# A change to a kernel

A Trainium2 kernel in Tile. Each change is traced through the code before it is run; then its result is given, and at the end why.

## The inputs

From the reference program:

~~~python
D_MODEL = 2048
BATCH = 1
SEQ = 512
DEPTH = 1
HEAD_DIM = 128
N_HEADS = D_MODEL // HEAD_DIM
N_HEADS_A = N_HEADS // 2
N_HEADS_B = N_HEADS - N_HEADS_A
WIDTH_A = N_HEADS_A * HEAD_DIM
WIDTH_B = N_HEADS_B * HEAD_DIM
DIL_CONFIGS = ((128, 1), (512, 4), (2048, 16))
DIL_BLOCK = 128
NSA_KV_GROUPS = 2
NSA_HPG = N_HEADS_B // NSA_KV_GROUPS
KV_WIDTH_B = NSA_KV_GROUPS * HEAD_DIM
CMP_BLOCK = 32
CMP_STRIDE = 16
CMP_HIDDEN = 2 * HEAD_DIM
SEL_BLOCK = 64
SEL_TOP_N = 16
SEL_FORCED_LOCAL = 2
SEL_Q_CHUNK = 64
FORCE_BONUS = 1.0e3
WIN_SIZE = 512
WIN_BLOCK = 128
N_GATES = 3
FFN_HIDDEN = -(-(8 * D_MODEL) // (3 * 256)) * 256
RMS_EPS = 1e-6
NEG_INF = -1e30
COL_SIZES = (WIDTH_A, WIDTH_A, WIDTH_A,
             WIDTH_B,
             KV_WIDTH_B, KV_WIDTH_B,
             KV_WIDTH_B, KV_WIDTH_B,
             KV_WIDTH_B, KV_WIDTH_B,
             N_HEADS_B * N_GATES)
P_IN = sum(COL_SIZES)
kernel_name = "hybrid_dilated_nsa_swiglu_block"
def setup_inputs(seed: int = 0) -> dict:
    key = jax.random.key(seed)
    ks = jax.random.split(key, 20)
    f32 = jnp.float32
    nrm = lambda k, shape, fan_in: jax.random.normal(k, shape, f32) * (fan_in ** -0.5)
    gain = lambda k, shape: 1.0 + 0.02 * jax.random.normal(k, shape, f32)
    return {
        "x": jax.random.normal(ks[0], (BATCH, SEQ, D_MODEL), f32),
        "norm1_g": gain(ks[1], (DEPTH, D_MODEL)),
        "w_in": nrm(ks[2], (DEPTH, D_MODEL, P_IN), D_MODEL),
        "cmp_pe_k": 0.1 * jax.random.normal(ks[3], (DEPTH, CMP_BLOCK, HEAD_DIM), f32),
        "cmp_w1_k": nrm(ks[4], (DEPTH, CMP_BLOCK * HEAD_DIM, CMP_HIDDEN), CMP_BLOCK * HEAD_DIM),
        "cmp_w2_k": nrm(ks[5], (DEPTH, CMP_HIDDEN, HEAD_DIM), CMP_HIDDEN),
        "cmp_pe_v": 0.1 * jax.random.normal(ks[6], (DEPTH, CMP_BLOCK, HEAD_DIM), f32),
        "cmp_w1_v": nrm(ks[7], (DEPTH, CMP_BLOCK * HEAD_DIM, CMP_HIDDEN), CMP_BLOCK * HEAD_DIM),
        "cmp_w2_v": nrm(ks[8], (DEPTH, CMP_HIDDEN, HEAD_DIM), CMP_HIDDEN),
        "grp_norm_a": gain(ks[9], (DEPTH, WIDTH_A)),
        "grp_norm_b": gain(ks[10], (DEPTH, WIDTH_B)),
        "w_out": nrm(ks[11], (DEPTH, WIDTH_A + WIDTH_B, D_MODEL), WIDTH_A + WIDTH_B),
        "norm2_g": gain(ks[12], (DEPTH, D_MODEL)),
        "w_gate": nrm(ks[13], (DEPTH, D_MODEL, FFN_HIDDEN), D_MODEL),
        "w_up": nrm(ks[14], (DEPTH, D_MODEL, FFN_HIDDEN), D_MODEL),
        "w_down": nrm(ks[15], (DEPTH, FFN_HIDDEN, D_MODEL), FFN_HIDDEN),
        "final_g": gain(ks[16], (D_MODEL,)),
    }
def setup_inputs(seed=0):
    import zlib
    import numpy as np
    out = dict(_drawn_inputs(seed))
    spreads = {}
    factors = {'norm1_g': 2.71,
     'cmp_pe_k': 8.0,
     'grp_norm_a': 15.389,
     'grp_norm_b': 15.802,
     'norm2_g': 5.2,
     'final_g': 8.433,
     'cmp_pe_v': 3.109}
    for name, (base, spread) in spreads.items():
        noise = np.random.default_rng([zlib.crc32(name.encode()), seed]).standard_normal(out[name].shape)
        drawn = base * np.exp(spread * noise) if base else spread * noise
        out[name] = __import__('jax').numpy.asarray(drawn.astype(out[name].dtype))
    for name, factor in factors.items():
        out[name] = (out[name] * factor).astype(out[name].dtype)
    return out
~~~

## The kernel

This version passes the check below. Parts that the changes do not touch are left out, as marked.

~~~python
import math
from collections import deque
from contextlib import ExitStack
import numpy as np
import concourse.bass as bass
import concourse.tile as tile
from concourse import mybir
from concourse._compat import with_exitstack
F32 = mybir.dt.float32
F32R = mybir.dt.float32r
AF = mybir.ActivationFunctionType
OP = mybir.AluOpType
S = 512
D = 2048
KB = D // 128
HD = 128
NH = 8
FF = 5632
FB = FF // 128
PH = 4
NPH = FB // PH
PASS2 = tuple(8 * b + a for a in range(8) for b in range(2))
EPS = 1e-6
BIG = 1e30
TWO = 1
AHEAD = (1, 2)
CLOSE = (1, 2, 3, 4)
OFF_QA, OFF_KA, OFF_VA, OFF_QB = 0, 1024, 2048, 3072
OFF_KC, OFF_VC, OFF_KS, OFF_VS, OFF_KW, OFF_VW, OFF_G = 4096, 4352, 4608, 4864, 5120, 5376, 5632
SM_G1, SM_G2, SM_GF, SM_GA, SM_GB, SM_PK, SM_PV = 0, 16, 32, 48, 56, 64, 96
NSM = 128
NCMP = 31
MH, ML, WH, WL = 32, 32, 16, 16
W1_AFTER = {"ks": (0, 0), "kw": (3, 3), "vs": (3, 3), "vw": (2, 2)}
def plan():
# ... lines 36 to 51 left out
    for half in (1, 0):
        p += [("out", nb, half) for nb in (range(KB) if half else PASS2)]
    p += [("quad", f, q) for f in range(FB) for q in range(4)]
    return p
IN_OFF = {"ks": OFF_KS, "kw": OFF_KW, "vs": OFF_VS, "vw": OFF_VW, "qb": OFF_QB, "qa": OFF_QA,
          "ka": OFF_KA, "va": OFF_VA}
@with_exitstack
def block_kernel(ctx: ExitStack, tc: tile.TileContext, xt, wst, wdn, smalls, wg, w2c, bias, ident_in, out):
    nc = tc.nc
    ctx.enter_context(tc.manual_schedule())
    units = plan()
    pe, act, dve, pool_e, sp = nc.tensor, nc.scalar, nc.vector, nc.gpsimd, nc.sync
    base = ctx.enter_context(tc.tile_pool(name="base", bufs=1))
    wp = ctx.enter_context(tc.tile_pool(name="wp", bufs=1))
    ps = ctx.enter_context(tc.tile_pool(name="ps", bufs=1, space=bass.MemoryType.PSUM))
    def placed(pool, n, at, **kw):
        return pool.tile([128, n + 64], F32R, **kw)[:, at:at + n]
    sm = base.tile([128, NSM], F32, name="sm")
    ident = base.tile([128, 128], F32, name="ident")
    ones = base.tile([128, 128], F32, name="ones")
    slot = {x: base.tile([128, KB * S + 64], F32R, name="a" + x) for x in "hl"}
    ah = slot["h"][:, MH:MH + KB * S].rearrange("p (a b) -> p a b", b=S)
    al = slot["l"][:, ML:ML + KB * S].rearrange("p (a b) -> p a b", b=S)
    dve.memset(ones, 1.0)
    act.activation(ident[:, :1], ones[:, :1], AF.Copy)
    warm = ps.tile([128, 512], F32, tag="misc", name="warm")
    for _ in range(12):
        pe.matmul(warm[:, :128], ones, ones, start=True, stop=True)
    raws = {}
    state = {"dma": 0, "split": 0}
    LA = 4
    def load_to(n):
        while state["dma"] < min(n, len(units)):
            u = state["dma"]
            t = wp.tile([128, 1024], F32, tag="raw", name="raw", bufs=LA)
            for k in range(2 if u < TWO else 1):
                c = slice(512 * k, 512 * k + 512) if u < TWO else slice(0, 1024)
                sp.dma_start(t[:, c], wst[u][:, c])
            raws[u] = t
            state["dma"] += 1
    late = {}
    jobs = []
    todo_b = deque()
    lag = deque()
    def wsplit(even):
        return (placed(wp, 512, MH if even else WH, tag="wh", name="wh", bufs=5),
                placed(wp, 512, ML if even else WL, tag="wl", name="wl", bufs=5))
    class Job:
        def __init__(self, src, prep=None, post=None, load=None, dst=None, even=False):
            self.src, self.prep, self.post, self.load, self.dst, self.even = src, prep, post, load, dst, even
        def first(self):
            if self.load:
                self.load()
            if self.prep:
                self.prep()
            self.h, self.l = self.dst() if self.dst else wsplit(self.even)
            act.activation(self.h, self.src(), AF.Copy)
        def second(self):
            dve.tensor_tensor(self.l, self.src(), self.h.bitcast(F32), op=OP.subtract)
            if self.post:
                self.post()
    def half_of(u, k):
        return lambda: raws[u][:, 512 * k:512 * k + 512]
    for u, d in enumerate(units):
        if d[0] != "quad":
            for k in range(2):
                jobs.append(Job(half_of(u, k), load=lambda u=u: load_to(u + 1), even=True))
    n_plain = len(jobs)
    total = n_plain + 14 * FB + KB * NPH
    def split_to(n):
        while state["split"] < min(n + 1, len(jobs)):
            i = state["split"]
            jobs[i].first()
            if i:
                jobs[i - 1].second()
            state["split"] += 1
            if state["split"] == total:
                jobs[i].second()
    def mm3(o, wh, wl, mh, ml, start, stop):
        pe.matmul(o, wh, mh, start=start, stop=False)
        pe.matmul(o, wh, ml, start=False, stop=False)
        pe.matmul(o, wl, mh, start=False, stop=stop)
    pos = {"half": 0}
    side_hook = [lambda: None]
    def next_half():
        i = pos["half"]
        pos["half"] += 1
        split_to(i + (AHEAD[i] if i < len(AHEAD) else 3 if i < len(jobs) - KB - 1 else 4))
        if i < n_plain:
            load_to(i // 2 + LA)
        while lag and lag[0][0] <= i:
            lag.popleft()[1]()
        j = jobs[i]
        return j.h, j.l
    def later(n, f):
        i = len(lag)
        while i and lag[i - 1][0] > pos["half"] + n:
            i -= 1
        lag.insert(i, (pos["half"] + n, f))
    def flush():
        while lag:
            lag.popleft()[1]()
    def run_unit(subs):
        for k in range(0, len(subs), 4):
            h, l = next_half()
            for s in range(4):
                o, mh, ml, st, sp_ = subs[k + s]
                mm3(o, h[:, 128 * s:128 * s + 128], l[:, 128 * s:128 * s + 128], mh, ml, st, sp_)
                if s % 2:
                    side_hook[0]()
    class Rsqrt:
        def __init__(self, cols, width, eps=None):
            nt = len(cols)
            p = ps.tile([128, 512], F32, tag="misc", name="prs")
# ... lines 166 to 168 left out
            rs = base.tile([128, 8, 8], F32, tag="rs", name="rs", bufs=2)
            self.v, self.y, self.z = v, y, z = rs[:, 0, :nt], rs[:, 1, :nt], rs[:, 2, :nt]
            if eps is None:
                dve.tensor_scalar(v, p[:, :32 * nt:32], 1.0 / width, EPS, op0=OP.mult, op1=OP.add)
            else:
                dve.scalar_tensor_tensor(v, p[:, :32 * nt:32], 1.0 / width, eps, op0=OP.mult, op1=OP.add)
            act.activation(y, v, AF.Sqrt)
            dve.reciprocal(y, y)
            dve.scalar_tensor_tensor(z, y, -0.5, v, op0=OP.mult, op1=OP.mult)
            dve.tensor_tensor(z, z, y, op=OP.mult)
            dve.scalar_tensor_tensor(y, z, 1.5, y, op0=OP.add, op1=OP.mult)
        def invert(self):
            dve.tensor_tensor(self.z, self.v, self.y, op=OP.mult)
            dve.tensor_scalar(self.v, self.v, EPS, None, op0=OP.mult)
    class Spread:
        def __init__(self, col):
            self.n = col.shape[-1]
            self.r = base.tile([128, 512], F32, tag="r", name="r", bufs=1)
            for t in range(self.n):
                dve.tensor_scalar(self.r[:, 128 * t:128 * t + 128], ident, col[:, t:t + 1], None, op0=OP.mult)
        def __call__(self, copy=True, tag="misc", bufs=1):
            pb = ps.tile([128, 512], F32, tag=tag, name="prb", bufs=bufs)
            for t in range(self.n):
                c = slice(128 * t, 128 * t + 128)
                pe.matmul(pb[:, c], ones, self.r[:, c], start=True, stop=True)
            if not copy:
                return pb
            act.activation(self.r[:, :128 * self.n], pb[:, :128 * self.n], AF.Copy)
            return self.r
    def tokens(*accs):
        return [[a[:, 128 * t:128 * t + 128] for a in accs] for t in range(accs[0].shape[-1] // 128)]
    def split_act(i, src, gain):
        act.activation(ah[:, i, :], src, AF.Copy, scale=gain)
        dve.scalar_tensor_tensor(al[:, i, :], src, gain, ah[:, i, :].bitcast(F32), op0=OP.mult,
                                 op1=OP.subtract)
    attn = ExitStack()
    ap_ = attn.enter_context(tc.tile_pool(name="attn", bufs=1))
    osb = ap_.tile([128, KB, S], F32, name="osb")
    gates = ap_.tile([128, 4, 32], F32, name="gates")[:, :, :24]
    kc = ap_.tile([128, 64], F32, name="kc")
    acc = ap_.tile([128, 2, S], F32, name="acc")
    cmp_ = ExitStack()
    cp = cmp_.enter_context(tc.tile_pool(name="cmp", bufs=1))
    kvs = cp.tile([128, 2, 2, 16, 2, 2, 32], F32R, name="kvs")
    wgt = cp.tile([128, KB, 24], F32, name="wgt")
    wgs = cp.tile([128, KB, 2, 24], F32R, name="wgs")
# ... lines 215 to 218 left out
    def tmp(name="tmp"):
        return ap_.tile([128, S], F32, tag="tmp", name=name, bufs=3)
    sp.dma_start(sm, smalls)
    xc = {}
    def load_x(k):
        t = tmp("xc")
        sp.dma_start(t, xt[k])
        xc[k] = t
    load_x(0)
    load_to(1)
    load_x(1)
    pc = [ps.tile([128, 512], F32, tag=t, name="pc", bufs=2) for t in ("proj", "proj", "sc", "sc")]
    def square(k, x):
        t = acc[:, 0, :] if k == 0 else cp.tile([128, S], F32, tag="ku", name="xsq", bufs=2)
        act.activation(t, x, AF.Square)
        if k:
            dve.tensor_tensor(acc[:, 0, :], acc[:, 0, :], t, op=OP.add)
    for k in range(KB):
        x = xc.pop(k)
        split_act(k, x, sm[:, SM_G1 + k:SM_G1 + k + 1])
        later(0 if k < KB - 1 else -1, lambda k=k, x=x: square(k, x))
        if k + 2 < KB:
            load_x(k + 2)
# ... lines 242 to 246 left out
    flush()
    act.activation(wgs[:, :, 0, :], wgt, AF.Copy)
    dve.tensor_tensor(wgs[:, :, 1, :], wgt, wgs[:, :, 0, :].bitcast(F32), op=OP.subtract)
    split_to(pos["half"] + 4)
    r1 = Rsqrt(tokens(acc[:, 0, :]), D)
    pg = ps.tile([128, 512], F32, tag="o", name="pg")
# ... lines 253 to 259 left out
    def kv_low():
        if pend:
            l, u, h = pend.pop()
            dve.tensor_tensor(l, u, h.bitcast(F32), op=OP.subtract)
    def kv_part(s, g, v):
        if not v:
            kv_src[0] = tmp()
            dve.tensor_tensor(kv_src[0], pc[2 * s + g], r1, op=OP.mult)
        tv = kv_src[0].rearrange("p (c i) -> p i c", i=16)
        c = (SM_PK, SM_PV)[s] + 16 * v
        u = cp.tile([128, S], F32, tag="ku", name="ku", bufs=2)
        uv = u.rearrange("p (i c) -> p i c", i=16)
        n = 32 - v
        if v:
            pool_e.memset(uv[:, :, 31:], 0.0)
        dve.tensor_tensor(uv[:, :, :n], tv[:, :, v:], sm[:, c:c + 16, None].to_broadcast([128, 16, n]), op=OP.add)
        h, l = (kvs[:, s, v, :, i, g, :] for i in range(2))
        act.activation(h, uv, AF.Copy)
        kv_low()
        pend.append((l, uv, h))
# ... lines 280 to 284 left out
    def task():
        (tasks.popleft() if tasks else kv_low)()
    side_hook[0] = task
    def gates_out():
        t = tmp()
        dve.tensor_tensor(t[:48, :], pg[:48, :], r1[:48, :], op=OP.mult)
        p = ps.tile([128, 4, 128], F32, tag="misc", name="pgt")
        for b in range(4):
            pe.transpose(p[:, b, :48], t[:48, 128 * b:128 * b + 128], ident[:48, :48])
        act.activation(gates, p[:, :, :24], AF.Copy)
        dve.tensor_tensor(gates, gates, p[:, :, 24:48], op=OP.add)
        act.activation(gates, gates, AF.Sigmoid)
    hid = {}
    def w1_unit(n):
        s, i = divmod(n, 8)
        if n == 0:
            hid[0] = ps.tile([128, 512], F32, tag="t", name="phid", bufs=2)
            hid[1] = ps.tile([128, 512], F32, tag="t", name="phid", bufs=2)
# ... lines 303 to 312 left out
        if i == 7:
            act.activation(hids[:, s, :], p[:, :256], AF.Copy)
    def compressed(s):
        pt = ps.tile([128, 512], F32, tag="misc", name="phidt")
# ... lines 317 to 330 left out
        p2 = ps.tile([128, 512], F32, tag="misc", name="pcmp")
# ... lines 332 to 335 left out
        else:
            for g in range(2):
# ... lines 338 to 340 left out
                v = et_h[:, 7 + 3 * g, :]
                act.activation(v[:96], p2[:96, 128 * g:128 * g + 128], AF.Copy)
                dve.tensor_tensor(v[32:64], p2[32:64, 128 * g:128 * g + 128], v[32:64].bitcast(F32), op=OP.subtract)
    comp = [compressed(0), compressed(1)]
    def in_unit(p, half):
        run_unit([(p, ah[:, 8 * half + k, :], al[:, 8 * half + k, :], half == 0 and k == 0,
                   half == 1 and k == 7) for k in range(8)])
    def kvq(tag):
        return ap_ if tag[1] in "sw" else late["pool"]
    def evac(p, tag, scale=None, keep=False):
        t = tmp()
        if scale is None:
            dve.tensor_tensor(t, p, r1, op=OP.mult)
        else:
            dve.scalar_tensor_tensor(t, p, scale, r1, op0=OP.mult, op1=OP.mult)
        ph, pl = (MH, ML) if tag[0] == "k" else (WH, WL)
        h = placed(kvq(tag), S, ph, tag=tag + "h", name=tag + "h")
        l = placed(kvq(tag), S, pl, tag=tag + "l", name=tag + "l")
        act.activation(h, t, AF.Copy)
        dve.tensor_tensor(l, t, h.bitcast(F32), op=OP.subtract)
        return (h, l, t) if keep else (h, l)
    def evac_v(p):
        t = tmp()
        dve.tensor_tensor(t, p, r1, op=OP.mult)
        return t
    def v_turn(t, tag):
        p = ps.tile([128, 512], F32, tag="misc", name="pv")
        for b in range(4):
            pe.transpose(p[:, 128 * b:128 * b + 128], t[:, 128 * b:128 * b + 128], ident)
        h = placed(kvq(tag), S, WH, tag=tag + "h", name=tag + "h")
        l = placed(kvq(tag), S, WL, tag=tag + "l", name=tag + "l")
        act.activation(h, p, AF.Copy)
        dve.tensor_tensor(l, p, h.bitcast(F32), op=OP.subtract)
        return (h, l)
    SCALE = -1.0 / math.sqrt(HD)
    def load_bias(i):
        b = late["pool"].tile([128, 640], F32, tag="bias", name="bias", bufs=2)
        sp.dma_start(b, bias[i])
        return b
    class Att:
        def __init__(self, kind, q, k, v, bias_t, gate, o, first, last, done=None):
            self.kind, self.q, self.k, self.v, self.bias = kind, q, k, v, bias_t
            self.gate, self.o, self.first, self.last, self.done = gate, o, first, last, done
            self.e = {}
            self.s_steps = [self.cmp_s] if kind == "cmp" else [lambda: self.s([3]), lambda: self.s([2]),
                                                               lambda: self.s([1, 0])]
            self.t_steps = [self.cmp_t, self.cmp_pv] if kind == "cmp" else [
                lambda: self.t([3]), lambda: self.t([2]), lambda: self.t([1, 0]), self.pv]
        def scale_rows(self, e, den, t, guard):
            if guard:
                dve.tensor_scalar(den, den, 1e-30, None, op0=OP.max)
            dve.reciprocal(den, den)
            if self.gate is None:
                dve.tensor_scalar(e, e, den, None, op0=OP.mult)
            else:
                dve.tensor_scalar(e, e, den, gates[:, t, self.gate:self.gate + 1], op0=OP.mult, op1=OP.mult)
        def s(self, tiles):
            p = ps.tile([128, 512], F32, tag="sc", name="psc", bufs=2)
            e = late["pool"].tile([128, 128 * sum(t + 1 for t in tiles)], F32, tag=f"e{tiles[0]}", name="e")
            st = late["pool"].tile([128, 4], F32, tag="st", name="st", bufs=4)
# ... lines 401 to 421 left out
        def t(self, tiles):
            p = ps.tile([128, 512], F32, tag="t", name="pt", bufs=2)
# ... lines 424 to 437 left out
        def pv(self):
            vh, vl = self.v()
            if self.first:
                self.o["p"] = ps.tile([128, 512], F32, tag="o", name="po")
            p = self.o["p"]
            for b in range(4):
# ... lines 444 to 447 left out
                mm3(p[:, 128 * q0:512], vh[:, 128 * b:128 * b + 128], vl[:, 128 * b:128 * b + 128], mh, ml,
                    self.first and b == 0, self.last and b == 3)
            if self.last:
                self.done(p)
        def cmp_s(self):
            p = ps.tile([128, 512], F32, tag="sc", name="psc", bufs=2)
            e = late["pool"].tile([128, 4, 32], F32, tag="ec", name="ec")
            e3 = late["e3"]
            st = late["pool"].tile([128, 16], F32, tag="stc", name="stc", bufs=2)
# ... lines 457 to 459 left out
            for t in range(4):
                dve.tensor_tensor_reduce(e[:, t, :NCMP], p[:, 32 * t:32 * t + NCMP],
                                         self.bias[:, 512 + 32 * t:512 + 32 * t + NCMP], 1.0, 1e29, OP.add,
                                         OP.min, st[:, t:t + 1])
                act.activation(e[:, t, :NCMP], e[:, t, :NCMP], AF.Exp, bias=st[:, t:t + 1], scale=-1.0,
                               accum_out=st[:, 4 + t:5 + t])
            dve.tensor_scalar(st[:, 4:8], st[:, 4:8], 1e-30, None, op0=OP.max)
# ... lines 467 to 471 left out
        def cmp_t(self):
            p = ps.tile([128, 512], F32, tag="t", name="pt", bufs=2)
            for t in range(4):
                pe.transpose(p[:96, 128 * t:128 * t + 128], late["e3"][:, t, :, :], ident)
            src = p.rearrange("p (b q) -> p b q", q=128)
            act.activation(et_h[:96, 0:4, :], src[:96], AF.Copy)
            dve.tensor_tensor(et_h[64:96, 0:4, :], src[64:96], et_h[64:96, 0:4, :].bitcast(F32), op=OP.subtract)
        def cmp_pv(self):
            self.o["p"] = ps.tile([128, 512], F32, tag="o", name="po")
            pe.matmul(self.o["p"], self.v(), et_h[:96, 0:4, :], start=True, stop=False)
# ... lines 482 to 484 left out
    SLACK = 2
    def step():
        now[0] += 1
        for _ in range(2):
            turn = cur["turn"]
            cur["turn"] ^= 1
            if turn == 0:
                if cur["t"] is None and cur["ready"] and cur["ready"][0][0] + SLACK < now[0]:
                    cur["t"] = cur["ready"].popleft()[1]
                    cur["ti"] = 0
                    cur["tat"] = -9
                a = cur["t"]
                if a is not None:
                    is_pv = cur["ti"] == len(a.t_steps) - 1
                    if is_pv and (cur["tat"] + SLACK > now[0] or (a.v is not None and not a.v.ready())):
                        continue
                    a.t_steps[cur["ti"]]()
# ... lines 502 to 506 left out
            else:
                if cur["s"] is None and queue and len(cur["ready"]) == 0:
                    if isinstance(queue[0], Att):
                        cur["s"] = queue.popleft()
# ... lines 511 to 514 left out
                a = cur["s"]
                if a is not None:
                    t = cur["t"]
                    if t is not None and t.kind != "cmp" and a.kind != "cmp" and cur["ti"] <= cur["si"]:
                        continue
                    a.s_steps[cur["si"]]()
# ... lines 521 to 526 left out
    def idle():
        return not queue and cur["s"] is None and cur["t"] is None and not cur["ready"]
    class V:
        def __init__(self, x=None):
            self.x = x
        def ready(self):
            return self.x is not None
        def __call__(self):
            return self.x
    first_acc = {0: True, 1: True}
    def head_done(i, grp):
        def f(p):
            act.activation(osb[:, i, :], p, AF.Copy)
            a = acc[:, grp, :]
            if first_acc[grp]:
                act.activation(a, p, AF.Square)
                first_acc[grp] = False
            else:
                t = tmp("osq")
                act.activation(t, p, AF.Square)
                pool_e.tensor_tensor(a, a, t, op=OP.add)
        return f
    def proj_block(upto=None):
        return ps.tile([128, 512], F32, tag="proj", name="pp", bufs=2)
    kv = {}
    n1 = 0
    def kv_group(g, w1):
        nonlocal n1
        for name in ("ks", "kw", "vs", "vw"):
            p = proj_block()
            for half in range(2):
                in_unit(p, half)
                if w1:
                    if name == "ks" and half == 0:
                        gates_out()
                    if W1_AFTER[name][half]:
                        while tasks or pend:
                            task()
                    for _ in range(W1_AFTER[name][half]):
# ... lines 566 to 577 left out
    late["pool"] = attn.enter_context(tc.tile_pool(name="attn2", bufs=1))
    et_h = placed(late["pool"], 13 * 128, MH, name="et_h").rearrange("p (a b) -> p a b", b=128)
    et_l = placed(late["pool"], 13 * 128, ML, name="et_l").rearrange("p (a b) -> p a b", b=128)
    late["e3"] = late["pool"].tile([128, 4, 3, 32], F32, name="ecs")
# ... lines 582 to 587 left out
    for j in range(NH):
# ... lines 589 to 613 left out
        for half in range(2):
            in_unit(p, half)
            if j == NH - 1 and half == 0:
                for i in range(8):
                    later(i // 2, lambda i=i: split_act(i, osb[:, 8 + i, :], sm[:, SM_GB + i:SM_GB + i + 1]))
        t = evac_v(p)
        queue.append(lambda t=t, v=v: setattr(v, "x", v_turn(t, "va")))
# ... lines 621 to 623 left out
    def load_dn():
        if dn_loads:
            k = dn_loads.popleft()
            dn[k] = wp.tile([128, 512], F32, tag="rawd", name="rawd", bufs=2)
            sp.dma_start(dn[k], wdn[k[0], k[1]])
    fin = []
    def load_fin(n):
        while len(fin) < min(n, KB // 2):
            k = 2 * len(fin)
            fin.append(wp.tile([128, 1024], F32, tag="raw", name="fin", bufs=LA))
            sp.dma_start(fin[-1].rearrange("p (n c) -> p n c", n=2), wdn[NPH - 1, k:k + 2].rearrange("n p c -> p n c"))
    def quad_jobs(f, order):
        u = base_u + 4 * f
        def q(i, k):
            return raws[u + i][:, 512 * k:512 * k + 512]
        def comb(o, a, b, op):
            return lambda: dve.tensor_tensor(o(), a(), b(), op=op)
        def nxt(i):
            return lambda: load_to(u + 4 + i + 1)
        r = {}
        for k in range(2):
            A11, A21, A22, A12 = (lambda i=i, k=k: q(i, k) for i in range(4))
            if f == 0:
                def s1(A11=A11, A21=A21, A22=A22):
                    comb(A11, A11, A21, OP.subtract)()
                    comb(A21, A21, A22, OP.add)()
                r["P1", k] = Job(A11, load=nxt(-1))
                r["P5", k] = Job(A21, prep=s1)
                r["P7", k] = Job(A11)
                r["P4", k] = Job(A22)
            else:
                r["P1", k] = Job(A11)
                r["P7", k] = Job(A11, prep=comb(A11, A11, A21, OP.subtract))
                r["P4", k] = Job(A22, post=comb(A21, A21, A22, OP.add))
                r["P5", k] = Job(A21)
            r["P6", k] = Job(A22, prep=comb(A22, A22, A11, OP.subtract))
            r["P2", k] = Job(A12)
            r["P3", k] = Job(A12, prep=comb(A12, A12, A22, OP.subtract))
        if f + 1 < FB:
            if f == 0:
                r["P6", 1].post = nxt(1)
                r["P3", 1].post = nxt(3)
            else:
                r["P6", 1].post = nxt(0)
                r["P5", 1].post = nxt(1)
                r["P3", 1].post = nxt(3)
        else:
            r["P6", 1].post = lambda: load_fin(1)
            r["P5", 1].post = lambda: load_fin(2)
            r["P3", 1].post = lambda: load_fin(LA)
        r["P1", 0].even = f in (1, 2) or f % 8 == 5
        return [r[p, k] for p in order for k in range(2)]
    ORDER0 = ("P1", "P5", "P2", "P7", "P4", "P6", "P3")
    ORDER = ("P1", "P7", "P4", "P6", "P5", "P2", "P3")
    def dn_job(p, nb):
        return Job(lambda: dn[p, nb], post=load_dn)
    def kept(nb):
        def f():
            t, n = ("", nb) if nb < 8 else ("B11" if nb < 12 else "T1", nb % 4)
            return tuple(slot[t + x][:, at + 512 * n:at + 512 * n + 512] for x, at in (("h", WH), ("l", WL)))
        return f
    sched = []
    for f in range(FB):
        qj = quad_jobs(f, ORDER if f else ORDER0)
        p = f // PH - 1
        nb = 0
        for i, name in enumerate(ORDER if f else ORDER0):
            sched.append(("q", f, name))
            jobs += qj[2 * i:2 * i + 2]
            if f and f % PH == 0 and i:
                for _ in range(3 if i < 5 else 4):
                    if nb < KB:
# ... lines 696 to 698 left out
    for nb in range(KB):
        jobs.append(Job(lambda nb=nb: fin[nb // 2][:, 512 * (nb % 2):512 * (nb % 2) + 512], dst=kept(nb),
                        post=(lambda nb=nb: load_fin(nb // 2 + LA + 1)) if nb % 2 else None))
    load_dn()
    load_dn()
    def out_unit(half, tag="proj"):
        p = ps.tile([128, 512], F32, tag=tag, name="pab", bufs=2)
        c = 8 - 8 * half
        run_unit([(p, ah[:, c + k, :], al[:, c + k, :], k == 0, k == 7) for k in range(8)])
        return p
    rest = {}
    def close_attention():
        side_hook[0] = lambda: None
        def norms():
            r = rest["r"] = Rsqrt(tokens(acc[:, 0, :]) + tokens(acc[:, 1, :]), NH * HD)
            r.invert()
        def turn_a():
            rest["a"] = Spread(rest["r"].z[:, :4])
        def turn_q():
            r = rest["r"]
            rest["a"] = rest["a"](False, "o")
            dve.tensor_tensor(r.z[:, 4:], r.y[:, 4:], r.z[:, :4], op=OP.mult)
            rest["q"] = Spread(r.z[:, 4:])
        def close():
            rest["q"] = rest["q"]()
            attn.close()
            ffn = rest["ffn"] = ctx.enter_context(tc.tile_pool(name="ffn", bufs=1))
            for name in ("B11", "T1", "B21", "T4"):
                for x in "hl":
                    slot[name + x] = ffn.tile([128, 2048 + 64], F32R, name=name + x)
                term[name] = tuple(slot[name + x][:, at:at + 2048].rearrange("p (a b) -> p a b", b=256)
                                   for x, at in (("h", MH), ("l", ML)))
            rest["hs"] = ffn.tile([128, KB, S], F32, name="hs")
            for nb in range(KB):
                sp.dma_start(rest["hs"][:, nb, :], xt[nb])
            for nb, p in pab:
                later(nb // 2, lambda nb=nb, p=p: add_b(nb, p))
        for i in range(8):
            later(i // 2, lambda i=i: split_act(8 + i, osb[:, i, :], sm[:, SM_GA + i:SM_GA + i + 1]))
        for n, f in zip(CLOSE, (norms, turn_a, turn_q, close)):
            later(n, f)
    def last_steps():
        step()
        if idle():
            close_attention()
    def add_b(nb, p):
        h = rest["hs"][:, nb, :]
        dve.tensor_tensor(h, h, rest["a"], op=OP.mult)
        dve.tensor_tensor(p, p, rest["q"], op=OP.mult)
        dve.tensor_tensor(h, h, p, op=OP.add)
    side_hook[0] = last_steps
    term = {}
    pab = []
    for nb in range(KB):
        while "hs" not in rest and (nb == 4 and not idle() or nb == 2 and (queue or cur["s"])):
            step()
        p = out_unit(1, ("proj", "sc", "t")[nb // 2 % 3])
        if "hs" in rest:
            later(0, lambda nb=nb, p=p: add_b(nb, p))
        else:
            pab.append((nb, p))
# ... lines 760 to 762 left out
    def ft(name="ft"):
        return ffn.tile([128, S], F32, tag="ft", name=name, bufs=2)
    sacc = ft("sacc")
    LO, HI = slice(0, 256), slice(256, 512)
    def gain2(nb):
        return sm[:, SM_G2 + nb:SM_G2 + nb + 1]
    def high(name, n, src, gain=1.0):
        act.activation(term[name][0][:, n, :], src, AF.Copy, scale=gain)
    def low(name, n, src, gain=None):
        h, l = (a[:, n, :] for a in term[name])
        if gain is None:
            dve.tensor_tensor(l, src, h.bitcast(F32), op=OP.subtract)
        else:
            dve.scalar_tensor_tensor(l, src, gain, h.bitcast(F32), op0=OP.mult, op1=OP.subtract)
    def terms(nb):
        h, k, n = hs[:, nb, :], hs[:, nb % 8, :], nb % 8
        g, gk = gain2(nb), gain2(nb % 8)
        sq = ps.tile([128, S], F32, tag="sc", name="sq", bufs=2)
        t = ps.tile([128, S], F32, tag="t", name="tm", bufs=2)
        def stt(o, a, b, op):
            dve.scalar_tensor_tensor(o, a, b, t[:, LO] if op != OP.bypass else t[:, HI], op0=OP.mult, op1=op)
        def sums():
            if nb:
                dve.tensor_tensor(sacc, sacc, sq, op=OP.add)
        def squares():
            act.activation(sq if nb else sacc, h, AF.Square)
        if nb < 8:
            def s1():
                dve.tensor_tensor(t[:, LO], h[:, HI], h[:, LO], op=OP.subtract)
                squares()
                high("B11", n, h[:, LO], g)
                high("T1", n, t[:, LO], g)
            def s2():
                sums()
                low("B11", n, h[:, LO], g)
                low("T1", n, t[:, LO], g)
            return [s1, s2]
        def s1():
            squares()
            act.activation(t[:, LO], k[:, HI], AF.Copy, scale=gk)
            high("B21", n, h[:, LO], g)
        def s2():
            dve.scalar_tensor_tensor(t[:, LO], h[:, HI], g, t[:, LO], op0=OP.mult, op1=OP.subtract)
            sums()
            low("B21", n, h[:, LO], g)
            high("T3", n, t[:, LO])
        def s3():
            dve.scalar_tensor_tensor(t[:, HI], k[:, LO], gk, t[:, LO], op0=OP.mult, op1=OP.add)
            low("T3", n, t[:, LO])
            high("T2", n, t[:, HI])
        def s4():
            dve.scalar_tensor_tensor(t[:, LO], h[:, LO], g, t[:, HI], op0=OP.mult, op1=OP.subtract)
            low("T2", n, t[:, HI])
            high("T4", n, t[:, LO])
        def s5():
            low("T4", n, t[:, LO])
        return [s1, s2, s3, s4, s5]
    for i in range(KB):
        nb = PASS2[i]
        p = out_unit(0)
        later(0, lambda nb=nb, p=p: dve.tensor_tensor(hs[:, nb, :], hs[:, nb, :], p, op=OP.add))
        for i, f in enumerate(terms(nb)):
            later(i + 1, f)
    for n in range(8):
        later(4 + n, lambda n=n: high("B22", n, hs[:, 8 + n, HI], gain2(8 + n)))
        later(5 + n, lambda n=n: low("B22", n, hs[:, 8 + n, HI], gain2(8 + n)))
    OPERAND = {"P1": "B11", "P2": "B21", "P3": "B22", "P4": "T4", "P5": "T1", "P6": "T2", "P7": "T3"}
    banks = {n: ps.tile([128, 512], F32, tag=t, name=n, bufs=2)
             for n, t in (("P1", "proj"), ("P7", "proj"), ("P4", "sc"), ("P6", "sc"), ("P3", "t"))}
    banks["P5"] = ps.tile([128, 512], F32, tag="o", name="P5")
    dbanks = {}
    st = {}
    def product(f, name):
        key = {"P2": "P1", "P3": "P5" if f else "P3"}.get(name, name)
        if key == name:
            st[key] = banks[name]
        p = st[key][:, :256]
        th, tl = term[OPERAND[name]]
        for k in range(2):
            h, l = next_half()
            for s in range(4):
                mm(p, h[:, 128 * s:128 * s + 128], l[:, 128 * s:128 * s + 128], th[:, 4 * k + s, :],
                   tl[:, 4 * k + s, :], key == name and k == 0 and s == 0, k == 1 and s == 3)
    def mm(o, wh, wl, mh, ml, start, stop):
        pe.matmul(o, wh, mh, start=start, stop=False, skip_group_check=True)
        pe.matmul(o, wh, ml, start=False, stop=False, skip_group_check=True)
        pe.matmul(o, wl, mh, start=False, stop=stop, skip_group_check=True)
    def finish(f, g, u, c):
        g, u = g[:, c], u[:, c]
        h, l = ah[:, 12 + f % PH, c], al[:, 12 + f % PH, c]
        act.activation(g, g, AF.Silu)
        def up():
            dve.tensor_tensor(u, u, g, op=OP.mult)
            act.activation(h, u, AF.Copy)
        n = 0 if c == LO else 1
        later(n, up)
        later(n + 1, lambda: dve.tensor_tensor(l, u, h.bitcast(F32), op=OP.subtract))
    def after(f, name):
        def x(k):
            return st[k][:, :256]
        def add(o, a, b):
            dve.tensor_tensor(o, a, b, op=OP.add)
        g, u = st.get("g"), st.get("u")
        if name == "P1":
            st["g"] = ft()
            st["u"] = ft() if f else None
            act.activation(st["g"][:, LO], x("P1"), AF.Copy)
        elif name == "P6":
            add(g[:, HI], g[:, LO], x("P6"))
            add(u[:, LO], g[:, HI], x("P7"))
            if not f:
                dve.tensor_tensor(g[:, LO], x("P1"), st["r2"][:, LO], op=OP.mult)
                add(u[:, HI], u[:, LO], x("P5"))
                add(u[:, LO], u[:, LO], x("P4"))
                add(g[:, HI], g[:, HI], x("P5"))
        elif name == "P5":
            add(u[:, HI], u[:, LO], x("P5"))
            add(u[:, LO], u[:, LO], x("P4"))
        elif name == "P2":
            dve.tensor_tensor(g[:, LO], x("P1"), st["r2"][:, LO], op=OP.mult)
            if f == FB - 1:
                finish(f, g, u, LO)
        elif name == "P3":
            add(g[:, HI], g[:, HI], x("P5" if f else "P3"))
            dve.tensor_tensor(g[:, HI], g[:, HI], st["r2"][:, HI], op=OP.mult)
            finish(f, g, u, HI if f == FB - 1 else slice(0, 512))
    def down(ph, nb):
        n = nb % (3 if ph else 2)
        if n not in dbanks:
            dbanks[n] = banks["P3"] if not n else (ps.tile([128, 512], F32, tag="t", name="pd", bufs=2) if n == 1 else
                                                ps.tile([128, 512], F32, tag="misc", name="pd"))
        p = dbanks[n]
        h, l = next_half()
        for i in range(PH):
            mm3(p, h[:, 128 * i:128 * i + 128], l[:, 128 * i:128 * i + 128], ah[:, 12 + i, :], al[:, 12 + i, :],
                i == 0, i == PH - 1)
        def add():
            if not ph:
                dve.tensor_tensor(hs[:, nb, :], hs[:, nb, :], st["inv"], op=OP.mult)
            dve.tensor_tensor(hs[:, nb, :], hs[:, nb, :], p, op=OP.add)
        later(1, add)
    for kind, a, b in sched:
        if kind == "d":
            down(a, b)
            continue
        f, name = a, b
        product(f, name)
        if f == 0:
            if name == "P7":
                r = st["rs2"] = Rsqrt(tokens(sacc), D, rab.v[:, :4])
                r.invert()
                dve.tensor_tensor(r.z, r.z, rab.y[:, :4], op=OP.mult)
            if name == "P6":
                st["inv"] = Spread(st["rs2"].z)(False)
                st["r2"] = Spread(st["rs2"].y)(tag="t", bufs=2)
                st["u"] = ft()
            if name in ("P1", "P6", "P3"):
                later(0 if name == "P1" else 1, lambda name=name: after(0, name))
        elif name in ("P1", "P6", "P5", "P2", "P3"):
            later({(FB - 1, "P2"): 0, (FB - 1, "P3"): 3}.get((f, name), 1), lambda f=f, name=name: after(f, name))
    def last():
        todo = deque()
        sacc = ft("sacc")
        sqt = ft("sqt")
        eps = st["rs2"].v
        w = {}
        sq = deque()
        def scaled(r, nb, n, th):
            h = hs[:, nb:nb + n, (LO, HI)[th]]
            dve.tensor_tensor(h, h, r[:, None, :256].to_broadcast([128, n, 256]), op=OP.mult)
            sp.dma_start(out[th, :, nb:nb + n, :], h)
        def square(nb, th):
            c = (LO, HI)[th]
            h = hs[:, nb, c]
            if nb == 0:
                act.activation(sacc[:, c], h, AF.Square)
            else:
                t = sqt[:, (LO, HI)[nb % 2]]
                act.activation(t, h, AF.Square)
                if nb < KB - 1:
                    (dve if nb > 12 else pool_e).tensor_tensor(sacc[:, c], sacc[:, c], t, op=OP.add)
            act.activation(h, h, AF.Copy, scale=sm[:, SM_GF + nb:SM_GF + nb + 1])
        r = None
        for th in range(2):
            c = (LO, HI)[th]
            for nb in range(KB):
                p = ps.tile([128, 512], F32, tag=("proj", "sc", "t")[nb % 3], name="pl", bufs=2)
                if not th:
                    w[nb] = next_half()
                wh, wl = w[nb]
                for i in range(PH):
                    mm3(p[:, :256], wh[:, 128 * i:128 * i + 128], wl[:, 128 * i:128 * i + 128],
                        ah[:, 12 + i, c], al[:, 12 + i, c], i == 0, i == PH - 1)
                if th and nb == 3:
                    r = Rsqrt(tokens(sacc[:, LO], sqt[:, HI]), D, eps[:, :2])
                h = hs[:, nb, c]
                for _ in range((1, 0, 2)[(2, 4).index(nb) + 1 if th and nb in (2, 4) else 0]):
                    if sq:
                        square(*sq.popleft())
                dve.tensor_tensor(h, h, p[:, :256], op=OP.add)
                sq.append((nb, th))
                if th and nb == 4:
                    r = Spread(r.y)
                if th and nb == 5:
                    r = r()
                    todo.extend((r, k, 2, 0) for k in range(0, KB, 2))
                if todo:
                    scaled(*todo.popleft())
        while sq:
            square(*sq.popleft())
        r = Rsqrt(tokens(sacc[:, HI], sqt[:, HI]), D, eps[:, 2:])
        r = Spread(r.y)(False)
        for k, n in ((0, 2), (2, 2), (4, 4), (8, 4), (12, 4)):
            scaled(r, k, n, 1)
# ... lines 977 to 983 left out
    mult = ((r <= 128).astype(np.float64) + (r % 4 == 0) + (r % 16 == 0)) * (r >= 0)
# ... lines 985 to 994 left out
def _layout(a):
# ... lines 996 to 1002 left out
    def cols(w, c, half):
        return w[1024 * half:1024 * half + 1024, c:c + 128].reshape(8, 128, 128).transpose(1, 0, 2)
    for i, u in enumerate(units):
        if u[0] == "c":
            b = w_in[256 * u[1]:256 * u[1] + 256, OFF_KC:OFF_KC + 512].reshape(2, 128, 512).transpose(1, 0, 2)
        elif u[0] == "w1":
            s, n = divmod(u[1], 8)
            b = w1[s][512 * n:512 * n + 512].reshape(4, 128, 256).transpose(1, 0, 2)
        elif u[0] == "in":
            b = cols(w_in, IN_OFF[u[1]] + 128 * u[2], u[3])
        elif u[0] == "out":
            b = cols(w_out, 128 * u[1], u[2])
        else:
            b = cols((w_gate, w_up)[u[2] in (1, 2)], 128 * u[1], u[2] > 1)
        wst[i] = b.reshape(128, 1024)
    wdn = np.ascontiguousarray(w_down.reshape(NPH, PH, 128, KB, 128).transpose(0, 3, 2, 1, 4))
    wdn = wdn.reshape(NPH, KB, 128, 512)
    sm = np.zeros((128, NSM), np.float32)
# ... lines 1021 to 1030 left out
_OUT = (2, 128, KB, 256)
def kernel(**inputs):
# ... lines 1033 to 1038 left out
    for name, a in laid.items():
        arrays[f"in_{name}_dram"] = a
        args.append(nc.dram_tensor(f"in_{name}_dram", a.shape, mybir.dt.from_np(a.dtype),
                                   kind="ExternalInput").ap())
    args.append(nc.dram_tensor("out_0_dram", _OUT, F32, kind="ExternalOutput").ap())
# ... lines 1044 to 1050 left out
~~~

## The check

Each version is built for the chip and then run in the instruction-level simulator with its race detector on. The run must end, and the outputs must be finite and agree with the reference within bounds. A version can fail by a data race, a semaphore race, a deadlock, NaN or inf, wrong values, a read of memory that it has not written, or a refusal by the build. The simulator fills memory that was never written with NaN and refuses most reads of bytes that still belong to an earlier tile. Tile gives a tile its slot at its first write; tiles of one tag take their slots in the order in which the code first writes them, while other ready work may be reordered; a deadlock over slots is found when the kernel is built.

## Change 1, to the kernel above

~~~diff
--- before.py
+++ after.py
@@ -79,7 +79,7 @@
         pe.matmul(warm[:, :128], ones, ones, start=True, stop=True)
     raws = {}
     state = {"dma": 0, "split": 0}
-    LA = 4
+    LA = 5
     def load_to(n):
         while state["dma"] < min(n, len(units)):
             u = state["dma"]
@@ -138,7 +138,7 @@
         pos["half"] += 1
         split_to(i + (AHEAD[i] if i < len(AHEAD) else 3 if i < len(jobs) - KB - 1 else 4))
         if i < n_plain:
-            load_to(i // 2 + LA)
+            load_to(i // 2 + 4)
         while lag and lag[0][0] <= i:
             lag.popleft()[1]()
         j = jobs[i]
@@ -636,45 +636,34 @@
         u = base_u + 4 * f
         def q(i, k):
             return raws[u + i][:, 512 * k:512 * k + 512]
-        def comb(o, a, b, op):
-            return lambda: dve.tensor_tensor(o(), a(), b(), op=op)
-        def nxt(i):
-            return lambda: load_to(u + 4 + i + 1)
+        def plus(o, x):
+            return lambda: pool_e.dma_start(o(), x(), accum_op=OP.add)
+        def load(i):
+            if f + 1 < FB:
+                return lambda: load_to(u + 4 + i + 1)
+            return lambda: load_fin((1, 2, 3, LA)[i])
+        def both(*fs):
+            def go():
+                for g in fs:
+                    g()
+            return go
         r = {}
         for k in range(2):
             A11, A21, A22, A12 = (lambda i=i, k=k: q(i, k) for i in range(4))
-            if f == 0:
-                def s1(A11=A11, A21=A21, A22=A22):
-                    comb(A11, A11, A21, OP.subtract)()
-                    comb(A21, A21, A22, OP.add)()
-                r["P1", k] = Job(A11, load=nxt(-1))
-                r["P5", k] = Job(A21, prep=s1)
-                r["P7", k] = Job(A11)
-                r["P4", k] = Job(A22)
-            else:
-                r["P1", k] = Job(A11)
-                r["P7", k] = Job(A11, prep=comb(A11, A11, A21, OP.subtract))
-                r["P4", k] = Job(A22, post=comb(A21, A21, A22, OP.add))
-                r["P5", k] = Job(A21)
-            r["P6", k] = Job(A22, prep=comb(A22, A22, A11, OP.subtract))
+            r["P1", k] = Job(A11, post=plus(A11, A21), load=load(-1) if not f and not k else None)
+            r["P4", k] = Job(A22, post=plus(A21, A22))
+            r["P7", k] = Job(A11, post=plus(A22, A11))
+            r["P5", k] = Job(A21)
+            r["P6", k] = Job(A22, post=plus(A22, A12))
             r["P2", k] = Job(A12)
-            r["P3", k] = Job(A12, prep=comb(A12, A12, A22, OP.subtract))
-        if f + 1 < FB:
-            if f == 0:
-                r["P6", 1].post = nxt(1)
-                r["P3", 1].post = nxt(3)
-            else:
-                r["P6", 1].post = nxt(0)
-                r["P5", 1].post = nxt(1)
-                r["P3", 1].post = nxt(3)
-        else:
-            r["P6", 1].post = lambda: load_fin(1)
-            r["P5", 1].post = lambda: load_fin(2)
-            r["P3", 1].post = lambda: load_fin(LA)
+            r["P3", k] = Job(A22)
+        for name, k, i in (("P4", 1, 0), ("P6", 0, 1), ("P6", 1, 2), ("P3", 1, 3)):
+            j = r[name, k]
+            j.post = both(j.post, load(i)) if j.post else load(i)
         r["P1", 0].even = f in (1, 2) or f % 8 == 5
         return [r[p, k] for p in order for k in range(2)]
-    ORDER0 = ("P1", "P5", "P2", "P7", "P4", "P6", "P3")
-    ORDER = ("P1", "P7", "P4", "P6", "P5", "P2", "P3")
+    ORDER0 = ("P1", "P4", "P2", "P7", "P5", "P6", "P3")
+    ORDER = ("P1", "P4", "P7", "P5", "P6", "P2", "P3")
     def dn_job(p, nb):
         return Job(lambda: dn[p, nb], post=load_dn)
     def kept(nb):
@@ -788,7 +777,7 @@
             act.activation(sq if nb else sacc, h, AF.Square)
         if nb < 8:
             def s1():
-                dve.tensor_tensor(t[:, LO], h[:, HI], h[:, LO], op=OP.subtract)
+                dve.tensor_tensor(t[:, LO], h[:, LO], h[:, HI], op=OP.subtract)
                 squares()
                 high("B11", n, h[:, LO], g)
                 high("T1", n, t[:, LO], g)
@@ -832,8 +821,10 @@
     banks["P5"] = ps.tile([128, 512], F32, tag="o", name="P5")
     dbanks = {}
     st = {}
+    def own(f):
+        return f == 0 or f % PH > 0
     def product(f, name):
-        key = {"P2": "P1", "P3": "P5" if f else "P3"}.get(name, name)
+        key = {"P2": "P1", "P3": "P3" if own(f) else "P5"}.get(name, name)
         if key == name:
             st[key] = banks[name]
         p = st[key][:, :256]
@@ -853,37 +844,37 @@
         act.activation(g, g, AF.Silu)
         def up():
             dve.tensor_tensor(u, u, g, op=OP.mult)
-            act.activation(h, u, AF.Copy)
+            act.activation(h, u, AF.Copy, scale=-1.0)
         n = 0 if c == LO else 1
         later(n, up)
-        later(n + 1, lambda: dve.tensor_tensor(l, u, h.bitcast(F32), op=OP.subtract))
+        later(n + 1, lambda: dve.scalar_tensor_tensor(l, u, -1.0, h.bitcast(F32), op0=OP.mult, op1=OP.subtract))
     def after(f, name):
         def x(k):
             return st[k][:, :256]
         def add(o, a, b):
             dve.tensor_tensor(o, a, b, op=OP.add)
+        def sub(o, a, b):
+            dve.tensor_tensor(o, a, b, op=OP.subtract)
         g, u = st.get("g"), st.get("u")
         if name == "P1":
             st["g"] = ft()
             st["u"] = ft() if f else None
             act.activation(st["g"][:, LO], x("P1"), AF.Copy)
         elif name == "P6":
-            add(g[:, HI], g[:, LO], x("P6"))
+            sub(g[:, HI], g[:, LO], x("P6"))
             add(u[:, LO], g[:, HI], x("P7"))
+            add(u[:, HI], u[:, LO], x("P5"))
+            sub(u[:, LO], u[:, LO], x("P4"))
+            if own(f):
+                add(g[:, HI], g[:, HI], x("P5"))
             if not f:
                 dve.tensor_tensor(g[:, LO], x("P1"), st["r2"][:, LO], op=OP.mult)
-                add(u[:, HI], u[:, LO], x("P5"))
-                add(u[:, LO], u[:, LO], x("P4"))
-                add(g[:, HI], g[:, HI], x("P5"))
-        elif name == "P5":
-            add(u[:, HI], u[:, LO], x("P5"))
-            add(u[:, LO], u[:, LO], x("P4"))
         elif name == "P2":
             dve.tensor_tensor(g[:, LO], x("P1"), st["r2"][:, LO], op=OP.mult)
             if f == FB - 1:
                 finish(f, g, u, LO)
         elif name == "P3":
-            add(g[:, HI], g[:, HI], x("P5" if f else "P3"))
+            add(g[:, HI], g[:, HI], x("P3" if own(f) else "P5"))
             dve.tensor_tensor(g[:, HI], g[:, HI], st["r2"][:, HI], op=OP.mult)
             finish(f, g, u, HI if f == FB - 1 else slice(0, 512))
     def down(ph, nb):
@@ -918,7 +909,7 @@
                 st["u"] = ft()
             if name in ("P1", "P6", "P3"):
                 later(0 if name == "P1" else 1, lambda name=name: after(0, name))
-        elif name in ("P1", "P6", "P5", "P2", "P3"):
+        elif name in ("P1", "P6", "P2", "P3"):
             later({(FB - 1, "P2"): 0, (FB - 1, "P3"): 3}.get((f, name), 1), lambda f=f, name=name: after(f, name))
     def last():
         todo = deque()
~~~

### Trace

1. Hunks in order.
- `LA = 5`: tag `raw` in `wp` goes from 4 to 5 slots of [128,1024] F32, 4 KiB per partition more; `load_fin` shares the tag.
- `load_to(i // 2 + 4)`: keeps the old distance for the plain units.
- `quad_jobs`: the vector combinations of A11, A21, A22, A12 become `pool_e.dma_start(o(), x(), accum_op=OP.add)` in job posts; loads move; `ORDER0` and `ORDER` change.
- `terms`: T1 is computed with the opposite sign.
- `own(f)` and `product`: P3 goes to its own bank, or onto P5 when f is 4, 8, ....
- `finish`: h and l are the negated u.
- `after`: signs change and the P5 work moves into the P6 branch; the P5 callback goes away.

2. Algebra of the weights. The layout line `(w_gate, w_up)[u[2] in (1, 2)]` makes A21 and A22 the up weights, unnegated in the printed line. Let the algorithm's lower row be the negated up weights. Then A11+A21 is S3. A21+A22 is -S1, A22+A11+A21 is -S2, and adding A12 gives S4. P5 is (-S1)(-T1), correct because T1 flipped. P6 and P4 come out negated, which matches `sub(g[:, HI], ...P6)` and `sub(u[:, LO], ...P4)`. Both u halves are then negative, and `scale=-1.0` with the `-1.0` in l restores them. Does flipping T1 disturb T2 or T3? T3 is built from `h[:, HI]` and `k[:, HI]`, and T2 from `k[:, LO]` plus T3, so neither reads T1. The signs hold.

3. The accumulate chain. P1's post writes A11 += A21. P4's post writes A21 += A22. P7 reads A11, and its post writes A22 += A11. P5 reads A21; P6 reads A22; P6's post adds A12; P3 reads A22. In `ORDER` P1, P4, P7, P5, P6, P2, P3 each summand has the required value. In `ORDER0` P2 only reads A12, so moving it earlier changes nothing. Accumulation from the Pool queue is the form the Trainium skill assigns to the software descriptor path. Its warning is that another access to the same bytes must wait for the completion semaphore. Every access here is through a tile, so the generated dependencies cover that. The chain closes on those dependencies.

4. Loads for a middle f. Unit u+4 needs the fifth slot or a released one. `load(0)` follows P4, with A11..A12 of f in four slots and the fifth free. `load(1)` follows P6 k=0, and the slot it takes is A11's. A11's last reader is P7's post of k=1, already written. `load(2)` takes A21's, whose last read is P5. `load(3)`, after P6 k=1, comes after A12 was read by the accumulate but before P2.
 Is that index right? `load(i)` calls `load_to(u + 4 + i + 1)`: i=0 loads A11', i=1 loads A21', i=2 loads A22', i=3 loads A12'. With five slots, A11' goes to the spare, A21' to A11's slot, A22' to A21's, and A12' to A12's, loaded after P3 k=1. This agrees with the last readers, A12 being last read before P3 k=1. No slot cycle appears.

5. PSUM. For own f, P3 starts in `banks["P3"]`, which is also `dbanks[0]`. Downs run only while f % 4 == 0 and f > 0, at i=1..5, in counts 3, 3, 3, 3, 4, so all 16 precede i=6. At f=4 P3 goes onto P5 and leaves the bank to the downs; at f=5 the downs have ended. For f=4 `after` P6 reads P5 at one half's delay, before P3's matmuls, since P2's two halves lie between. Own f adds P5 in the P6 branch and P3 later; otherwise the sum P5+P3 is added once. This closes.

6. f = 0 operand readiness, since `ORDER0` moves P4 from index 4 to index 1. Who writes T4 before P4 reads it? Take H as `pos["half"]` after the last `out_unit(0)`. `PASS2` ends 6, 14, 7, 15, so the last nb is 15, with n = 7. Its five steps are placed by `later(i + 1, f)`, so s1..s5 have keys H+1..H+5. T4's high part, `high("T4", n, t[:, LO])`, is in s4, key H+4. Its low part is in s5, key H+5.

7. The first trips of the schedule: `sched` for f=0 has no downs, so P1 then P4.
- P1 k=0: i=H, runs keys up to H.
- P1 k=1: i=H+1, runs s1.
- P4 k=0: i=H+2, runs s2; reads T4 n=0..3.
- P4 k=1: i=H+3, runs s3; reads `th[:, 4 * k + s, :]`, n=4..7.
At s=3 the matmuls read T4h and T4l at n=7, while s4 and s5 are still in `lag`. Is there a `flush()` in between? The lines from the `PASS2` loop to `product` are printed and hold none; `next_half` runs only `lag[0][0] <= i`.

8. Is n=6 written? nb=14 was followed two units later by nb=15, so its pos is H-4 and s5 has key H+1: written. Only n=7 is missing.
 With the old order P4 came at i=H+8, after H+5. Other early operands: P2 at H+4 reads B21, whose low part is s2 at H+2. P7 at H+6 reads T3 from s3, in time. P5 at H+8 reads T1, finished with nb=7.

9. What stands in those bytes? T4's slots come from `ffn`, opened in `close` after `attn.close()`, so they are fresh tiles over the attention pools' space or never-written space. `kept` writes only ah/al, B11 and T1, and much later. Nothing else printed writes T4's n=7. Under `tc.manual_schedule()` the reads come first in the written order; a dependency can only be on an earlier write, and none exists, so the later s4 and s5 become writes after the read. Each read takes 256 columns of unwritten bytes, or of an earlier tile's bytes.

10. Space. `base` is at least 70144 B, `wp` becomes 47616 B (20480 raw, 23040 splits, 4096 rawd) and `ffn` 104448 B: 222208 B printed, against 218112 B before. The earlier total already exceeds 208 KiB yet passes, so the scratch reserve is not the usual one; its setting may be in the left-out part of `kernel`. The sum is 7168 B under 224 KiB. The attention phase cannot be formed from the printed lines. A build refusal over space or descriptor scratch remains possible but is not shown.

11. Weighing. The sign algebra, accumulate chain, slots and banks close. The certain fault on every schedule is P4 at f=0, k=1, s=3 reading T4 n=7 before s4 and s5 write it. The forecast is a read of memory not yet written, or still an earlier tile's. NaN in P4 would be its consequence, and a refusal over space ranks below as only possible.

Verdict before the run: it reads memory that it has not written, or goes out of bounds (chance of passing: 4 in 100).

### Result

The version read memory that it had not written, or went out of bounds.

~~~text
RuntimeError: Attempt to read data for sbuf tensor T4h_6296 (id: 940) accessed memory that's potentially conflicting with
  - vwh_3827 (line 68, id: 605)
~~~

## Trying a fix

Steps 6, 7 and 9 found this fault: the message's `T4h_6296` (id 940) is P4's T4 operand at f=0, and `vwh_3827` (line 68, id 605) is the attention tile whose bytes the unwritten T4 n=7 columns still hold. The new `ORDER0` set it off.

~~~diff
--- before.py
+++ after.py
@@ -663,5 +663,5 @@
         r["P1", 0].even = f in (1, 2) or f % 8 == 5
         return [r[p, k] for p in order for k in range(2)]
-    ORDER0 = ("P1", "P4", "P2", "P7", "P5", "P6", "P3")
+    ORDER0 = ("P1", "P2", "P4", "P7", "P5", "P6", "P3")
     ORDER = ("P1", "P4", "P7", "P5", "P6", "P2", "P3")
     def dn_job(p, nb):
~~~

P4 k=1 now runs at H+5, whose `next_half` issues s5 before the matmuls. P2 k=1 runs at H+3, after B21's low part at H+2, and the P1 copy at H+2 precedes P2's first matmul. A12 is still unchanged there, and the accumulate chain keeps its order. The new risk is a hidden one: the last f's P3 bank, of tag `t`, is read at +3, and the tag `t` tiles of `last` need a slot free. Chance of passing: 68 in 100.

The patched version passed the check.

The run confirms that P4 at halves H+4 and H+5 passes; the patched version was not run on a chip. The patch cures the fault with no wait added: it keeps every hunk of the change and gives up only P4's place ahead of P2 at f=0. No half is to spare, since s5 and P4's second half share H+5. The feared clash over the tag `t` slot did not show. A `flush()` after the `PASS2` loop would also issue these writes before P4 (not run).

## Why change 1 failed

A read needs an earlier write, and Tile cannot wait for a write that is issued later. The rule comes from the order in which the code issues its instructions, and the message bears it out. Before the change only distance put T4's last writes ahead of P4 in the order of issue: P4 stood fifth in `ORDER0`, and no flush tied it to T4's last callbacks. A chip would be harmed too (not run): the matmul would use stale bytes.

The trace in hindsight. The forecast was right, and for the right cause. Steps 6 and 7 decided it by counting halves against `lag` keys; step 8 is right that only n=7 is missing, and its numbers for n=6 hold. In `PASS2`, nb=15 comes two units, four halves, after nb=14, so nb=14's position is H-4 and its s5 has key H+1. That callback is issued by the `next_half` of P1 k=1, two halves before P4 k=1. One claim does not fit the code: step 4's "`load(3)`, after P6 k=1, comes after A12 was read by the accumulate but before P2". The tuple `("P3", 1, 3)` ties `load(3)` to P3 k=1, after P2 in `ORDER`; the end of that step gives the right place. Step 9 left open unwritten or earlier bytes; the message settles the latter. Step 10's space doubt is settled as far as the build goes: the version reached the simulator, and the patched version keeps `LA = 5`. The totals 222208 and 7168 recount correctly. The patched version keeps the accumulating DMAs for every f, so its pass agrees with the sign algebra, chain and slots of steps 2 to 5.

To carry over. When a change reorders consumers of operands produced through a delayed-callback queue, count each new position against the keys of the callbacks that write the slices read there, high and low parts both.
